# A change to a kernel

A Trainium2 kernel in raw Bass. Each change is traced through the code before it is run; then its result is given, and at the end why.

## The inputs

From the reference program:

~~~python
D_MODEL = 1024
BATCH = 1
SEQ = 512
DEPTH = 2
N_MIXERS = 2
N_A_LAYERS = (DEPTH + 1) // 2
N_B_LAYERS = DEPTH // 2
EPS = 1e-6
HG_HEADS = 6
HG_KDIM = 128
HG_VDIM = 128
HG_CHUNK = 64
HG_F = HG_HEADS * HG_KDIM
HG_V = HG_HEADS * HG_VDIM
MLA_HEADS = 6
MLA_Q_LORA = 384
MLA_KV_LORA = 256
MLA_NOPE = 128
MLA_ROPE = 64
MLA_QK = MLA_NOPE + MLA_ROPE
MLA_VDIM = 128
ROPE_THETA = 10000.0
Q_BLOCK = 128
MEM_LEN = 256
MEM_HEADS = 4
MEM_HDIM = 64
MEM_W = MEM_HEADS * MEM_HDIM
MIX_W = 768
OUT_W = MIX_W + MEM_W
HG_IN_W = 2 * HG_F + 2 * HG_V + MEM_W
MLA_IN_W = MLA_Q_LORA + MLA_KV_LORA + MLA_ROPE + MEM_W
D_FF = 2816
CONV_W = 3
DEPTH_2 = 1
CTX_LEN = 256
GRID_W = 64
W_CONV = 512
W_FNO = 512
N_FGROUPS = 4
N_HEADS = 8
HEAD_DIM = 64
W_ATTN = N_HEADS * HEAD_DIM
WIN_H = 8
WIN_W = 16
Q_BLOCK_W = 16
K_BLOCK_W = 2 * WIN_W
N_BRANCH = 3
NEG_INF = -1e30
D_IN = 4 * W_CONV + 2 * W_FNO + 4 * W_ATTN + N_BRANCH * D_MODEL
KV_LO = 4 * W_CONV + 2 * W_FNO + W_ATTN
def setup_inputs(seed=0):
    out = dict(first_inputs(seed))
    for name, value in second_inputs(seed + 1).items():
        if name != "x":
            out[name + "_2"] = value
    return out
def setup_inputs(seed=0):
    import zlib
    import numpy as np
    out = dict(_drawn_inputs(seed))
    spreads = {}
    factors = {'mix_norm_g': 3.416,
     'ffn_norm_g': 2.847,
     'mem_norm_g': 8.0,
     'mem_q_norm_g': 8.0,
     'mem_k_norm_g': 8.0,
     'conv_b': 2.941,
     'hg_lb_logits': 2.729,
     'hg_out_norm_g': 4.768,
     'mla_qa_norm_g': 8.0,
     'mla_kva_norm_g': 8.0,
     'mla_q_norm_g': 8.0,
     'mla_k_norm_g': 8.0,
     'ctx_2': 8.0,
     'c_ctx_2': 3.944,
     'norm_g_2': 5.454,
     'b_ada_2': 8.0,
     'b_in_2': 8.0,
     'b_conv_2': 64.0,
     'rpb_2': 200.0,
     'w_br_c_2': 2.769}
    for name, (base, spread) in spreads.items():
        noise = np.random.default_rng([zlib.crc32(name.encode()), seed]).standard_normal(out[name].shape)
        drawn = base * np.exp(spread * noise) if base else spread * noise
        out[name] = __import__('jax').numpy.asarray(drawn.astype(out[name].dtype))
    for name, factor in factors.items():
        out[name] = (out[name] * factor).astype(out[name].dtype)
    return out
~~~

## The kernel

This version passes the check below. Parts that the changes do not touch are left out, as marked.

~~~python
from contextlib import ExitStack
import numpy as np
import concourse.bass as bass
from concourse import mybir
from concourse.alu_op_type import AluOpType as ALU
F32, F32R, U32, I32 = mybir.dt.float32, mybir.dt.float32r, mybir.dt.uint32, mybir.dt.int32
ACT = mybir.ActivationFunctionType
AX = mybir.AxisListType.X
P, T, D, KC = 128, 512, 1024, 8
NMEM = 256
FF = 2816
FC = FF // P
HH = 6
SLOT = 2048
DSLOT = 11 * P
EPS = 1e-6
NEG = -1e30
KCS = [0, 8, 24, 32]
S_Z0 = 0
S_M = S_Z0 + 6
S_Z0B = S_M + 4
S_O0 = S_Z0B + 7
S_U0 = S_O0 + 4
S_D0 = S_U0 + 22
S_Z1 = S_D0 + 16
S_UQ = S_Z1 + 4
S_UKV = S_UQ + 3
S_O1 = S_UKV + 3
S_U1 = S_O1 + 4
S_D1 = S_U1 + 22
S_QKV = S_D1 + 16
# ... lines 32 to 42 left out
VEC = [("mix0", 8), ("mix1", 8), ("ffn0", 8), ("ffn1", 8), ("mem0", 8), ("mem1", 8),
       ("cw0", 132), ("cw1", 132), ("cb0", 44), ("cb1", 44), ("bin", 64), ("bada", 24), ("ng2", 8),
       ("fin", 8), ("wc2", 12), ("bc2", 4), ("cc", 16), ("lb", 18), ("hgo", 1), ("qa", 3), ("kva", 2),
       ("qnn", 1), ("qnr", 1), ("knn", 1), ("knr", 1), ("mq0", 1), ("mq1", 1), ("mk0", 1), ("mk1", 1)]
VOFF, _n = {}, 0
for _name, _c in VEC:
# ... lines 49 to 55 stand in the diff
    COFF[_name] = _n
    _n += _c
NC = _n
NC0 = COFF["b64"]
# ... lines 60 to 64 left out
class Chain:
    def __init__(self, eng, sem):
        self.eng, self.sem, self.n = eng, sem, 0
    def __call__(self, ins):
        self.n += 1
        ins.then_inc(self.sem, 1)
        self.eng.wait_ge(self.sem, self.n)
def build(nc, dr, out):
    KB = 1024
    base = 16512
    RAW, WHI, WLO, HR, XT, CONST, SCR, WORK = (base + KB * k for k in (0, 16, 32, 48, 80, 96, 106, 118))
    def at(name, off, shape, dt=F32):
        return nc.alloc_sbuf_tensor_at(name, shape, dt, offset=off)
    wraw = at("wraw", RAW, [P, 2, SLOT])
    whi = at("whi", WHI, [P, 2, SLOT], F32R)
    wlo = at("wlo", WLO, [P, 2, SLOT], F32R)
    hh = at("hh", HR, [P, KC, T], F32R)
    hl = at("hl", HR + 16 * KB, [P, KC, T], F32R)
    xT = at("xT", XT, [P, KC, T])
    con = at("con", CONST, [P, NC])
    vec = at("vec", CONST + 4 * ((NC + 7) // 8 * 8), [P, NV])
    so = CONST + 4 * ((NC + 7) // 8 * 8) + 4 * ((NV + 7) // 8 * 8)
    small = at("small", so, [P, 176])
    rstdn = at("rstdn", so + 176 * 4, [P, T])
    assert so + 176 * 4 + 2 * KB <= SCR, so + 176 * 4 + 2 * KB - SCR
    scr = at("scr", SCR, [P, 4, T])
    km1 = at("km1", SCR + 8 * KB, [P, 2, NMEM])
    vm1 = at("vm1", SCR + 10 * KB, [P, 2, NMEM])
    sqacc, rstd = scr[:, 0, :], scr[:, 1, :]
    tb = [scr[:, 2, :], scr[:, 3, :]]
    def w(name, kb, shape, dt=F32):
        return at(name, WORK + int(kb * KB), shape, dt)
# ... lines 97 to 102 stand in the diff
    msq = w("msq", 68, [P, 3, NMEM])
    mtok = w("mtok", 76, [P, 2, D])
    sqx, rstd2 = w("sqx", 76, [P, T]), w("rstd2", 78, [P, T])
    hq, hk, hb, hgate = (w(n, k, [P, HH, T]) for n, k in (("hq", 0), ("hk", 12), ("hb", 24), ("hgate", 36)))
    hv = w("hv", 48, [P, 4, HH * P])
# ... lines 108 to 156 left out
    ytok = w("ytok", 16, [P, 4, D])
    ps = nc.alloc_psum_tensor("ps", [P, 8, T], F32)
    def cc(name, a=0, n=None):
        return con[:, COFF[name] + a:COFF[name] + a + (n or dict(CON)[name])]
    def vv(name, j=0, n=1):
        return vec[:, VOFF[name] + j:VOFF[name] + j + n]
# ... lines 163 to 172 stand in the diff
        raw_ready = [sem("raw_ready0"), sem("raw_ready1")]
# ... lines 174 to 180 stand in the diff
        nx_hi, nx_lo, f_sc = sem("nx_hi"), sem("nx_lo"), sem("f_sc")
        t_ready, thi_ready, split_done = sem("t_ready"), sem("thi_ready"), sem("split_done")
        yn_ready, hn_sq, hn_mm, hn_rstd, hn_done = (sem(n) for n in ("yn_ready", "hn_sq", "hn_mm", "hn_rstd", "hn_done"))
        ch_act, ch_dve = sem("ch_act"), sem("ch_dve")
        f_acc, f_tap, f_conv, f_silu, f_g, f_hi, f_lo = (sem(n) for n in ("f_acc", "f_tap", "f_conv", "f_silu", "f_g", "f_hi", "f_lo"))
        g_act, g_dve = sem("g_act"), sem("g_dve")
        lv_k, lv_q, lv_t, lv_mm, lv_cp = (sem(n) for n in ("lv_k", "lv_q", "lv_t", "lv_mm", "lv_cp"))
# ... lines 188 to 193 stand in the diff
        bm_ready, ctx_used = sem("bm_ready"), sem("ctx_used")
        w_sc, w_mx, w_ex, w_pn, w_tp, w_pt, w_pv, w_o = (
            sem(n) for n in ("w_sc", "w_mx", "w_ex", "w_pn", "w_tp", "w_pt", "w_pv", "w_o"))
        pos_in, rp_d, rp_a, rot_mm, rot_rd, kq_ready = (sem(n) for n in ("pos_in", "rp_d", "rp_a", "rot_mm", "rot_rd", "kq_ready"))
        q_act = sem("q_act")
        ctx_in, b_in, dft_in = sem("ctx_in"), sem("b_in"), sem("dft_in")
        vt_c, vt_tr, vt_ev = sem("vt_c"), sem("vt_tr"), sem("vt_ev")
        df_mm, df_ev, df_w = sem("df_mm"), sem("df_ev"), sem("df_w")
# ... lines 202 to 209 stand in the diff
        Q_H2 = Q_Y1 + 8
        Q_CTX = Q_H2 + 8
        Q_BC = Q_CTX + 8
# ... lines 213 to 234 left out
        def units(kind):
            if kind == "mem":
                return [(2, h // 2, h % 2 == 1 and tt == 3) for h in range(4) for tt in range(4)]
            return [(i + 1, h, i == 3) for h in range(HH) for i in range(4)]
        def fill_bank(m):
# ... lines 240 to 246 stand in the diff
                wd = src.shape[1]
                sp.dma_start(wraw[:, s % 2, 0:wd], src).then_inc(raw_ready[s % 2], 16)
            def load_many(s0, n, dram):
                wd = dram.shape[2]
                i0 = 0
                while s0 + i0 < 2 or (n - i0) % 2:
                    load(s0 + i0, dram[i0])
                    i0 += 1
                with sp.Fori(0, (n - i0) // 2) as i:
                    for u in range(2):
                        s = s0 + i0 + u
# ... lines 258 to 264 stand in the diff
                sp.wait_ge(y_ev, 4 * q + 4)
                sp.dma_start(out.rearrange("a (t p) d -> p (a t) d", p=P)[:, :, q * T:(q + 1) * T],
                             ytok[:, :, q * T:(q + 1) * T]).then_inc(out_done, 16)
            sp.wait_ge(out_done, 32)
        @block.tensor
        def _(pe):
            mm = nc.tensor.matmul
# ... lines 272 to 281 left out
            def first_slot(S, q, ready=split_done, xh=hh, xl=hl):
                pe.wait_ge(lo_ready, S + 1)
                for k in range(8):
                    pe.wait_ge(ready, q + k + 1)
                    for b in range(2):
                        o, w_ = ps[:, 2 * (S % 2) + b, :], wv(S % 2, 256, off=b * P)
                        mm(o, w_(0, k), xh[:, k, :], start=(k == 0), stop=False)
                        mm(o, w_(0, k), xl[:, k, :], start=False, stop=False)
                        last = mm(o, w_(1, k), xh[:, k, :], start=False, stop=(k == 7))
                last.then_inc(used, 1)
# ... lines 292 to 295 left out
            def slot_loop(S, n, body, lead=1, q=None, early=False, raw=None):
                if raw is None:
                    pe.wait_ge(emptied, S - 1 if early else S)
                i0 = n % 2
                if raw is not None:
                    raw_slot(S, *raw)
                    pe.wait_ge(emptied, S)
                    pe.wait_ge(lo_ready, S + 2)
                    body((S + 1) % 2).then_inc(used, 1)
                    i0 = 2
                elif q is not None:
                    first_slot(S, q)
                    if not i0:
                        pe.wait_ge(lo_ready, S + 2)
                        body((S + 1) % 2).then_inc(used, 1)
                        i0 = 2
                elif i0:
                    pe.wait_ge(lo_ready, S + 1)
                    body(S % 2).then_inc(used, 1)
                m = (n - i0) // 2
                if m == 0:
                    return
                if m == 1:
                    for u in range(2):
                        s = S + i0 + u
                        pe.wait_ge(emptied, max(s - lead, S - 1 if early else S))
                        pe.wait_ge(lo_ready, s + 1)
                        body(s % 2).then_inc(used, 1)
                    return
                with pe.Fori(0, m) as i:
                    for u in range(2):
                        s = S + i0 + u
                        pe.wait_ge(emptied, 2 * i + (s - lead))
                        pe.wait_ge(lo_ready, 2 * i + (s + 1))
                        body(s % 2).then_inc(used, 1)
            def plain(par, act=None, K=8):
# ... lines 332 to 334 left out
                return last
            def ada_slot(a):
                if a >= 4:
# ... lines 338 to 349 stand in the diff
                    last = nc.tensor.transpose(ps[:, 4 + n % 2, tt * P:(tt + 1) * P], xtok[:, tt, n * P:(n + 1) * P], cc("ident"))
                last.then_inc(tr, 1)
            def norm_sum(n):
                pe.wait_ge(sq_added, 8 * n + 7)
                mm(ps[:, 7, :], cc("ones"), sqacc, start=True, stop=False)
                pe.wait_ge(sq_ready, 8 * n + 8)
                mm(ps[:, 7, :], cc("ones"), tb[1], start=False, stop=True).then_inc(sum_ready, 1)
            def out_slots(S, q, early=False, xh=hh, xl=hl):
                def body(par):
                    return plain(par, lambda a, k: (xh, xl)[a][:, k, :])
                pe.wait_ge(emptied, S - 1 if early else S)
                first_slot(S, q, xh=xh, xl=xl)
                slot_loop(S + 1, 2, body, early=early)
                s = S + 3
                pe.wait_ge(emptied, s - 1)
                pe.wait_ge(lo_ready, s + 1)
# ... lines 366 to 380 stand in the diff
                for j in range(4):
# ... lines 382 to 404 stand in the diff
                s = S_M + 2 * l
                pe.wait_ge(split_done, Q_MEM + 8 * l + 8)
                pe.wait_ge(emptied, s - 1)
                pe.wait_ge(lo_ready, s + 1)
                for b in range(2):
                    last = three(ps[:, 2 * (s % 2), b * NMEM:(b + 1) * NMEM], wv(s % 2, 256, off=b * P), act, 8)
# ... lines 411 to 413 left out
                pe.wait_ge(lo_ready, s + 1)
# ... lines 415 to 421 left out
            def hn_sums(r, mats):
                if r >= 2:
                    pe.wait_ge(hn_rstd, r - 1)
                for j, m in enumerate(mats):
# ... lines 426 to 428 left out
                    mm(ps[:, 4 + r % 2, :], lhs, rhs, start=(j == 0), stop=(j == len(mats) - 1)).then_inc(hn_mm, 1)
# ... lines 430 to 441 left out
            for k in range(8):
# ... lines 443 to 454 left out
                if b == 0:
                    pe.wait_ge(emptied, s)
                    pe.wait_ge(lo_ready, s + 1)
# ... lines 458 to 466 left out
                    last = nc.tensor.transpose(ps[:, n % 2, c * P:(c + 1) * P], hk[:, n, c * P:(c + 1) * P], cc("ident"))
# ... lines 468 to 510 left out
                            last = nc.tensor.transpose(ps[:, b, j * P:(j + 1) * P], prs[kind][:, u % 3, j * P:(j + 1) * P], cc("ident"))
# ... lines 512 to 520 left out
            def mem_attention(l, q, kmm, vmm):
                def scores(n, b):
                    h, tt = n // 4, n % 4
# ... lines 524 to 531 left out
                prs["mem"] = (pr0, pr1)[l]
                r = (H_QM0, H_QM1)[l]
                attention("mem", (A_M0, A_M1)[l], (G_M0, G_M1)[l], scores, pv, lambda: pe.wait_ge(hn_done, r + 2))
            pts = [pt0, pt1]
# ... lines 536 to 542 stand in the diff
                        s = S_D + 2 * n
                        pe.wait_ge(emptied, 4 * i + (s - 2))
                        for hf in range(2):
                            pe.wait_ge(lo_ready, 4 * i + (s + hf + 1))
                            if n == 0 and hf == 1:
                                pe.wait_ge(f_lo, 22 * layer + 22)
                            par = (s + hf) % 2
                            for k in range(11):
                                for m, (a, b) in enumerate(((0, 0), (0, 1), (1, 0))):
                                    last = mm(ps[:, 4 + n, :], (whi, wlo)[a][:, par, k * P:(k + 1) * P],
                                              (gh, gl)[b][:, 11 * hf + k, :],
# ... lines 554 to 560 stand in the diff
            def uq(par):
                for b in range(3):
                    last = three(ps[:, uq_bank(par, b), :], wv(par, 384, off=b * P), hv_(), 3)
                return last
            slot_loop(S_UQ, 3, uq)
# ... lines 566 to 578 left out
            def rotate(n, x):
                if n:
                    pe.wait_ge(rot_rd, n)
                mm(ps[:, 6, :], cc("rot"), x, start=True, stop=True).then_inc(rot_mm, 1)
            pe.wait_ge(kq_ready, 1)
            pe.wait_ge(emptied, S_O1)
            rotate(0, z1[:, 5, :])
            def k_sums(h):
# ... lines 587 to 590 left out
                mm(ps[:, 4 + r % 2, :], *half(0, sqk[:])(0), start=False, stop=True).then_inc(hn_mm, HN_IN[r])
# ... lines 592 to 602 left out
            def mla_scores(n, b):
                h, i = n // 4, n % 4
                r = slice(64 * (h % 2), 64 * (h % 2) + 64)
                wd = (i + 1) * P
# ... lines 607 to 626 left out
                    last = nc.tensor.transpose(ps[:, 4 + n % 2, j * P:(j + 1) * P], ctok[:, mt, k * P:(k + 1) * P], cc("ident"))
# ... lines 628 to 650 left out
            for u in range(2):
# ... lines 652 to 656 left out
                for j in (2 * u, 2 * u + 1):
                    pe.wait_ge(vt_c, j + 1)
                    for q in range(3):
# ... lines 660 to 662 left out
                        for i in range(4 if q < 2 else 2):
                            src = vtmp[:, j % 2, (4 * q + i) * P:(4 * q + i + 1) * P] if q < 2 else wvc[:, j, i * P:(i + 1) * P]
                            last = nc.tensor.transpose(ps[:, 6 + n % 2, i * P:(i + 1) * P], src, cc("ident"))
# ... lines 666 to 700 left out
                            last = nc.tensor.transpose(ps[:, 6 + e, c * P:(c + 1) * P], pr2[:, e, c * P:(c + 1) * P], cc("ident"))
# ... lines 702 to 740 left out
            for n in range(8):
# ... lines 742 to 744 left out
                for i in range(2):
                    tt = 2 * q + i
# ... lines 747 to 767 left out
                    last = nc.tensor.transpose(ps[:, k % 2, tt * P:(tt + 1) * P], yT[:, k, tt * P:(tt + 1) * P], cc("ident"))
                last.then_inc(y_tr, 1)
        @block.gpsimd
        def _(pool):
            def lo(s, i=None, wd=SLOT):
                n = s + 1 if i is None else 2 * i + (s + 1)
                pool.wait_ge(hi_ready, n)
                nc.gpsimd.tensor_tensor(wlo[:, s % 2, 0:wd], wraw[:, s % 2, 0:wd], whi[:, s % 2, 0:wd].bitcast(F32),
                                        ALU.subtract).then_inc(lo_ready, 1)
            def lo_many(s0, n, wd=SLOT):
                if n % 2:
                    lo(s0, wd=wd)
                s0 += n % 2
                if n < 2:
                    return
# ... lines 783 to 788 stand in the diff
            for k in range(1, 8):
                h = 1 << k - 1
# ... lines 791 to 828 left out
        def _(act):
            A = nc.scalar.activation
            link = Chain(act, ch_act)
            state = {"conv": 0, "q": 0, "ada": False}
            act.dma_start(con[:, 0:NC0], dr["con"][:, 0:NC0]).then_inc(c_in, 16)
            act.dma_start(vec[:], dr["vec"]).then_inc(v_in, 16)
            def load_ada(a):
# ... lines 836 to 846 stand in the diff
                if s >= 2 or i is not None:
                    act.wait_ge(used, k * step + (s - 1))
                act.wait_ge(raw_ready[s % 2], k * (16 * h) + 16 * (s // 2 + 1))
                wd = DSLOT if i is None and (S_D0 <= s < S_Z1 or S_D1 <= s < S_QKV) else SLOT
                A(whi[:, s % 2, 0:wd], wraw[:, s % 2, 0:wd], ACT.Copy).then_inc(hi_ready, 1)
            def conv_upto(n):
                while state["conv"] <= min(n, NS - 1):
                    conv(state["conv"])
                    state["conv"] += 1
            def hi(dst, src=None, wd=T):
                q = state["q"]
                act.wait_ge(t_ready, q + 1)
                A(dst, (src if src is not None else tb[q % 2])[:, 0:wd], ACT.Copy).then_inc(thi_ready, 1)
                state["q"] += 1
            def hi_x(g, k):
                A(hh[:, k, :], xT[:, k, :], ACT.Copy, scale=vv(g, k)).then_inc(nx_hi, 1)
            def squares(n, wait, ks=range(8)):
                for k in ks:
                    wait(k)
                    i = 8 * n + k
                    if i >= 2:
                        act.wait_ge(sq_added, i - 1)
                    A(tb[k % 2], xT[:, k, :], ACT.Square).then_inc(sq_ready, 1)
            def rnorm(i, src, dst, scale, eps):
                act.wait_ge(sum_ready, i + 1)
# ... lines 872 to 903 stand in the diff
                conv_upto(5 + l)
                for k in range(8):
                    hi(mh[l][:, k, :], wd=NMEM)
# ... lines 907 to 939 left out
            A(hq[:], hq[:], ACT.Silu).then_inc(g_act, 1)
# ... lines 941 to 946 left out
            act.wait_ge(emptied, S_O0)
            A(hgate[:], hgate[:], ACT.Silu).then_inc(g_act, 1)
            nc.scalar.preload_act_table_set("natural_log_exp_and_others")
            hn_pipe([(H_HG + h, lambda h=h: hn_sq_(H_HG + h, [(lambda: act.wait_ge(ho_cp, h + 1), hA[:, h, :])]), 1.0 / P, cc("e1"),
# ... lines 951 to 953 left out
            def attention(kind, U0, G0, prb, evac, pvbuf, xh, chunk):
                us = units(kind)
                for n in range(len(us) + 4):
                    if n < len(us):
                        u = U0 + n
                        wd = us[n][0] * P
# ... lines 960 to 964 left out
                    if 2 <= n < len(us) + 2:
# ... lines 966 to 971 left out
                        dst, src = evac(m, ps[:, (7, 3)[u % 2], :])
# ... lines 973 to 975 left out
            def mem_att(l):
                def evac(m, b):
                    h, tt = m // 4, m % 4
# ... lines 979 to 982 left out
            def out_proj(S, n, g=None):
                conv_upto(S + 1)
                conv_upto(S + 2)
                for j in range(4):
                    conv_upto(S + j + 1)
                    for k in (2 * j, 2 * j + 1):
                        i = 8 * n + k
                        if k == 6:
                            act.wait_ge(half_taken, n // 2 + 1)
                        else:
                            act.wait_ge(emptied, S + j + 1)
                        if g:
                            hi_x(g, k)
                        act.wait_ge(sq_added, i - 1)
                        A(tb[k % 2], xT[:, k, :], ACT.Square).then_inc(sq_ready, 1)
                state["conv"] += S + 5 < NS
# ... lines 999 to 1024 left out
            def ffn_down(S, n, g=None):
                for k in range(8):
                    for j in (1, 2):
                        conv_upto(S + 2 * k + j)
                    act.wait_ge(emptied, S + 2 * k + 2)
                    if g:
                        hi_x(g, k)
                    i = 8 * n + k
                    act.wait_ge(sq_added, i - 1)
                    A(tb[k % 2], xT[:, k, :], ACT.Square).then_inc(sq_ready, 1)
                state["conv"] += 1
# ... lines 1036 to 1113 left out
            for j in range(4):
# ... lines 1115 to 1122 left out
                for cb in range(4):
                    src = wvr[:, j, :].rearrange("p (r c) -> p r c", c=64)[:, :, KCS[cb]:KCS[cb] + 32]
# ... lines 1125 to 1201 left out
        def _(dve):
            V = nc.vector
            TT, TS, STT = V.tensor_tensor, V.tensor_scalar, V.scalar_tensor_tensor
            link = Chain(dve, ch_dve)
            state = {"q": 0, "pend": None}
            def flush():
                if state["pend"] is None:
                    return
                q, src, dh, dl = state["pend"]
                dve.wait_ge(thi_ready, q + 1)
                TT(dl, src, dh.bitcast(F32), ALU.subtract).then_inc(split_done, 1)
                state["pend"] = None
            def split(emit, dh, dl, src=None, wd=T):
                q = state["q"]
                t = (src if src is not None else tb[q % 2])[:, 0:wd]
                if q >= 2:
                    dve.wait_ge(split_done, q - 1)
                emit(t).then_inc(t_ready, 1)
                state["q"] += 1
                flush()
                state["pend"] = (q, t, dh, dl)
            def add_sq(n, k):
# ... lines 1224 to 1231 left out
                else:
                    V.tensor_copy(sqacc, tb[k % 2]).then_inc(sq_added, 1)
            def add_msq(buf, n, k):
                i = 8 * n + k
                dve.wait_ge(msq_ready, i + 1)
                if k:
                    dve.wait_ge(msq_added, i)
# ... lines 1239 to 1261 stand in the diff
                return ps[:, 2 * (s % 2) + b, :]
            def copy(dst, src):
                return TS(dst, src, 1.0, None, ALU.mult)
            def hn_apply(r, ops):
                dve.wait_ge(hn_rstd, r + 1)
                for n, (dst, src, g) in enumerate(ops):
                    ins = STT(out=dst, in0=src, scalar=g, in1=rst(r), op0=ALU.mult, op1=ALU.mult)
                ins.then_inc(hn_done, 1)
            def take_z0(s):
                j = s - S_Z0 if s < S_M else s - S_Z0B + 6
# ... lines 1272 to 1316 stand in the diff
                V.tensor_copy((km0, km1)[l][:].rearrange("p a b -> p (a b)"), bank(s, 0)).then_inc(emptied, 1)
                empty(s + 1)
                V.tensor_copy((vm0, vm1)[l][:].rearrange("p a b -> p (a b)"), bank(s + 1, 0)).then_inc(emptied, 1)
            for l in range(2):
                kk = (km0, km1)[l][:].rearrange("p a b -> p (a b)")
                hn_apply(H_KM + l, [(kk, kk, vv(f"mk{l}"))])
# ... lines 1323 to 1326 left out
            TT(e3, l3, mxl.unsqueeze(1).to_broadcast([P, 3, HH]), ALU.subtract).then_inc(g_dve, 1)
# ... lines 1328 to 1339 left out
            TS(hk[:], hb[:], -1.0, 1.0, ALU.mult, ALU.add).then_inc(g_dve, 1)
# ... lines 1341 to 1344 left out
            for k in range(8):
                for hf in range(2):
                    dve.wait_ge(lv_mm, 2 * k + hf + 1)
                    if k == 0:
# ... lines 1349 to 1353 left out
                        STT(out=q, in0=q, scalar=SC, in1=hb[:, 3 * hf:3 * hf + 3, :], op0=ALU.mult, op1=ALU.mult).then_inc(lv_q, 1)
# ... lines 1355 to 1362 left out
                    src = ps[:, 3 * hf:3 * hf + 3, :].rearrange("p a t -> p (a t)").rearrange("p (c g t) -> p c g t", c=12, t=2 * h)[:, :, :, h:2 * h]
                    dst = hA[:, 3 * hf:3 * hf + 3, :].rearrange("p a t -> p (a t)").rearrange("p (c g t) -> p c g t", c=12, t=2 * h)[:, :, :, h:2 * h]
                    V.copy_predicated(dst, msk.unsqueeze(1).to_broadcast([P, 12, n, h]), src).then_inc(lv_cp, 1)
# ... lines 1366 to 1397 left out
            def attention(kind, U0, G0, prb, consume):
                us = units(kind)
                for n in range(len(us) + 4):
                    if n < len(us):
                        u = U0 + n
                        wd = us[n][0] * P
# ... lines 1404 to 1406 left out
                    if 1 <= n < len(us) + 1:
                        u = U0 + n - 1
                        wd = us[n - 1][0] * P
# ... lines 1410 to 1412 left out
                        TS(x, x, rc[:, u % 4:u % 4 + 1], None, ALU.mult).then_inc(pn_ready, 1)
# ... lines 1414 to 1423 left out
            def round_slot(s):
                dve.wait_ge(used, s - 1)
                dve.wait_ge(sq_ready, sq_count[s])
                dve.wait_ge(raw_ready[s % 2], 16 * (s // 2 + 1))
                V.tensor_copy(whi[:, s % 2, :], wraw[:, s % 2, :]).then_inc(hi_ready, 1)
            sq_count = {S_O0 + 5: 16, S_D0 + 17: 24, S_O1 + 5: 32, S_D1 + 17: 40}
            def out_proj(S, n, gate=None, nx=None, g=None):
                def use(k):
                    if g:
                        lo_x(nx, g, k)
                    add_sq(n, k)
                def update(s, k):
                    x = xT[:, k, :]
                    if gate is None:
                        return TT(x, x, bank(s, k % 2), ALU.add)
                    return STT(out=x, in0=bank(s, k % 2), scalar=gate(k), in1=x, op0=ALU.mult, op1=ALU.add)
                for j in range(3):
                    empty(S + j)
                    update(S + j, 2 * j)
                    update(S + j, 2 * j + 1).then_inc(emptied, 1)
                    for k in (2 * j - 2, 2 * j - 1):
                        if k >= 0:
                            use(k)
                for k in (4, 5):
                    use(k)
                dve.wait_ge(half_used, n // 2 + 1)
                update(S + 3, 6).then_inc(half_taken, 1)
                use(6)
                empty(S + 3)
                update(S + 3, 7).then_inc(emptied, 1)
# ... lines 1454 to 1460 stand in the diff
                dve.wait_ge(rstd_ready, 2 * layer + 3)
                with dve.Fori(0, 11) as i:
                    for u in range(2):
# ... lines 1464 to 1469 left out
                        TT(pa, pa, rstdn[:], ALU.mult).then_inc(f_sc, 1)
                        TT(pb, pb, rstdn[:], ALU.mult).then_inc(f_sc, 1)
# ... lines 1472 to 1487 left out
                        TT(gl[:].rearrange("p c t -> p (c t)")[:, sl_], a,
                           gh[:].rearrange("p c t -> p (c t)")[:, sl_].bitcast(F32), ALU.subtract).then_inc(f_lo, 1)
            def ffn_down(S, n, nx=None, g=None):
                def use(k):
                    if g:
                        lo_x(nx, g, k)
                    add_sq(n, k)
                dve.wait_ge(f_lo, 22 * (n // 2))
                for k in range(8):
                    empty(S + 2 * k + 1)
                    x = xT[:, k, :]
                    TT(x, x, ps[:, 4 + k % 2, :], ALU.add).then_inc(emptied, 2)
                    if k:
                        use(k - 1)
# ... lines 1502 to 1508 stand in the diff
            link(TS(ang, ang, cc("inv"), None, ALU.mult))
            for j in range(2):
                n_, r_ = rtmp[:, 1, :], posf[:, j, :]
                link(TS(n_, ang, 1.0 / TWO_PI, 0.25 * j, ALU.mult, ALU.add))
                link(TS(n_, n_, MAGIC, -MAGIC, ALU.add, ALU.add))
                link(STT(out=r_, in0=n_, scalar=-C1, in1=ang, op0=ALU.mult, op1=ALU.add))
# ... lines 1515 to 1518 left out
                TS(r_, r_, 3.1415925, -3.1415925, ALU.min, ALU.max).then_inc(rp_d, 1)
            dve.wait_ge(rstd_ready, 4)
# ... lines 1521 to 1535 left out
            TS(z1[:, 5, :], z1[:, 5, :], vv("knr"), None, ALU.mult).then_inc(kq_ready, 1)
# ... lines 1537 to 1558 left out
            for n in range(2 * HH):
# ... lines 1560 to 1569 left out
                STT(out=x[:, h, :], in0=x[:, h, :], scalar=vv(g), in1=rst(r), op0=ALU.mult, op1=ALU.mult).then_inc(hn_done, 1)
                if n in (2, 4, 6):
                    rope(mqr[:, n // 2 - 1, :], mqr[:, n // 2 - 1, :], n // 2)
            for j in range(2):
                hn_apply(H_QM1 + j, [(z1[:, 6 + j, :], z1[:, 6 + j, :], vv("mq1"))])
            attention("mla", A_MLA, G_MLA, pr1, take(0, oh1, ol1))
# ... lines 1576 to 1582 stand in the diff
                dve.wait_ge(rstd_ready, i)
                for k in range(8):
                    def emit(t):
                        link(STT(out=t, in0=src[:, k, :], scalar=gsc[:, 2 * k + c:2 * k + c + 1], in1=rs, op0=ALU.mult, op1=ALU.mult))
                        return TS(t, t, mod[:, 2 * k + c:2 * k + c + 1], None, ALU.add)
                    split(emit, dh[:, k, :], dl[:, k, :], wd=wd)
                flush()
            norm_mod(6, xT, rstd, 8, 0, hh, hl, T)
            def ctx_in_half(half):
                for n in (2 * half, 2 * half + 1):
                    dve.wait_ge(tr, 12 + n + 1)
                    V.tensor_copy(ctxT[:, 2 * n:2 * n + 2, :].rearrange("p a b -> p (a b)"), ps[:, 4 + n % 2, :]).then_inc(ev, 1)
# ... lines 1595 to 1599 left out
            B_AX, B_AB, B_AC, B_AZ, B_FU, B_FZ, B_Q, B_K, B_V, B_CZ, B_GA, B_GF, B_GC = 0, 4, 8, 12, 16, 20, 24, 28, 32, 36, 40, 48, 56
# ... lines 1601 to 1638 left out
            def take_fill(i):
                empty(W_FILL + i)
                for b in range(2):
                    dst, bb = (wcz[:, 2 + b, :], B_CZ + 2 + b) if i == 0 else (sgc[i - 1][:, b, :], B_GC + 2 * (i - 1) + b)
# ... lines 1643 to 1767 left out
            dve.wait_ge(rstd_ready, 8)
            for k in range(8):
                STT(out=yT[:, k, :], in0=xT[:, k, :], scalar=vv("fin", k), in1=rstd, op0=ALU.mult, op1=ALU.mult).then_inc(yn_ready, 1)
# ... lines 1771 to 1783 left out
def constants():
# ... lines 1785 to 1794 left out
    for cb in range(4):
# ... lines 1796 to 1798 left out
        c["winmask"][:, cb * 32:(cb + 1) * 32] = np.where((kc >= lo[:, None]) & (kc < lo[:, None] + 16), 0, NEG)
    for l in range(7):
# ... lines 1801 to 1806 stand in the diff
def layout(i):
    d = {"x": i["x"], "mem": i["mem"], "pos": i["positions"], "ctx": i["ctx_2"]}
    mk, z = i["w_mem_kv"], slots(i["hg_w_in"][0], 8, 256)
    d["w0"] = np.concatenate([z[:6], slots(mk[0], 8, 256), slots(mk[1], 8, 256), z[6:9], z[12:13], z[9:12]])
# ... lines 1811 to 1854 left out
def kernel(**inputs):
# ... lines 1856 to 1858 left out
    arrays, dr = {}, {}
    for name, a in layout({k: np.asarray(v) for k, v in inputs.items()}).items():
        a = np.ascontiguousarray(a)
        arrays["in_" + name] = a
        dr[name] = nc.dram_tensor("in_" + name, a.shape, mybir.dt.from_np(a.dtype), kind="ExternalInput").ap()
# ... lines 1864 to 1866 left out
~~~

## The check

Each version is built for the chip and then run in the instruction-level simulator with its race detector on. The run must end, and the outputs must be finite and agree with the reference within bounds. A version can fail by a data race, a semaphore race, a deadlock, NaN or inf, wrong values, a read of memory that it has not written, or a refusal by the build. The simulator fills memory that was never written with NaN and refuses most reads of bytes that still belong to an earlier tile.

## Change 1, to the kernel above

~~~diff
--- before.py
+++ after.py
@@ -49,7 +49,7 @@
     VOFF[_name] = _n
     _n += _c
 NV = _n
-CON = [("ones", 128), ("ident", 128), ("inv", 1), ("e1", 1), ("e64", 1), ("e192", 1), ("b64", 128), ("rot", 128), ("causal", 128), ("winmask", 128),
+CON = [("ones", 128), ("ident", 128), ("inv", 1), ("e1", 1), ("e64", 1), ("e192", 1), ("sel", 2), ("b64", 128), ("rot", 128), ("causal", 128), ("winmask", 128),
        ("lvl", 448)]
 COFF, _n = {}, 0
 for _name, _c in CON:
@@ -97,6 +97,7 @@
     xtok = w("xtok", 0, [P, 4, D])
     ada = w("ada", 24, [P, 3, SLOT])
     arow = w("arow", 48, [P, 12, 256])
+    cspad = w("cspad", 74, [P, 8, 32])
     mh = [w(f"mh{l}", 24 + 16 * l, [P, KC, NMEM], F32R) for l in range(2)]
     ml = [w(f"ml{l}", 32 + 16 * l, [P, KC, NMEM], F32R) for l in range(2)]
     memT = w("memT", 60, [P, KC, NMEM])
@@ -163,10 +164,10 @@
     nmx, sm, rc = small[:, 0:4], small[:, 4:8], small[:, 8:12]
     lbt, oml = small[:, 12:18], small[:, 18:24]
     lbx = small[:, 24:48]
-    cs = small[:, 48:64]
     mod = small[:, 64:112]
     gsc = small[:, 112:128]
     chunk_decay = small[:, 128:152]
+    rtok = small[:, 152:156]
     with ExitStack() as ctx:
         def sem(name):
             return ctx.enter_context(nc.semaphore(name))
@@ -174,7 +175,8 @@
         hi_ready, lo_ready = sem("hi_ready"), sem("lo_ready")
         used = sem("used")
         emptied = sem("emptied")
-        x_in, v_in, c_in, k_in, m_in = (sem(n) for n in ("x_in", "v_in", "c_in", "k_in", "m_in"))
+        x_in = [sem(f"x_in{i}") for i in range(4)]
+        v_in, c_in, k_in, m_in = (sem(n) for n in ("v_in", "c_in", "k_in", "m_in"))
         tr, ev = sem("tr"), sem("ev")
         sq_ready, sq_added, sum_ready, rstd_ready = sem("sq_ready"), sem("sq_added"), sem("sum_ready"), sem("rstd_ready")
         msq_ready, msq_added = sem("msq_ready"), sem("msq_added")
@@ -188,6 +190,7 @@
         st_tr, st_tc, st_kv, st_s = (sem(n) for n in ("st_tr", "st_tc", "st_kv", "st_s"))
         ho_mm, ho_cp = sem("ho_mm"), sem("ho_cp")
         ada_in = [sem(f"ada_in{i}") for i in range(3)]
+        cs_zero = sem("cs_zero")
         ada_used, ada_cs, ada_row, ada_t, mod_ready = (sem(n) for n in ("ada_used", "ada_cs", "ada_row", "ada_t", "mod_ready"))
         sc_ready, mx_ready, ex_ready, pn_ready, tp_ready, pt_ready, pv_done, o_read = (
             sem(n) for n in ("sc_ready", "mx_ready", "ex_ready", "pn_ready", "tp_ready", "pt_ready", "pv_done", "o_read"))
@@ -202,8 +205,7 @@
         half_used, half_taken = sem("half_used"), sem("half_taken")
         y_tr, y_ev, out_done = sem("y_tr"), sem("y_ev"), sem("out_done")
         block = ctx.enter_context(nc.Block())
-        Q_H0 = 0
-        Q_MEM = Q_H0 + 8
+        Q_MEM = 0
         Q_Y0 = Q_MEM + 16
         Q_C1 = Q_Y0 + 8
         Q_Y1 = Q_C1 + 5
@@ -240,7 +242,9 @@
             return ps[:, m % 3, :]
         @block.sync
         def _(sp):
-            sp.dma_start(xtok[:], dr["x"].rearrange("a (t p) d -> p (a t) d", p=P)).then_inc(x_in, 16)
+            def load_x(q):
+                sp.dma_start(xtok[:, :, 256 * q:256 * q + 256],
+                             dr["x"].rearrange("a (t p) d -> p (a t) d", p=P)[:, :, 256 * q:256 * q + 256]).then_inc(x_in[q], 16)
             def load(s, src):
                 if s >= 2:
                     sp.wait_ge(lo_ready, s - 1)
@@ -258,7 +262,18 @@
                         src = dram[bass.ds(2 * i + (i0 + u), 1), :, :].rearrange("a p n -> (a p) n")
                         sp.wait_ge(lo_ready, 2 * i + (s - 1))
                         sp.dma_start(wraw[:, s % 2, 0:wd], src).then_inc(raw_ready[s % 2], 16)
-            load_many(0, S_O0, dr["w0"])
+            load_x(0)
+            load_x(1)
+            load(0, dr["w0"][0])
+            load_x(2)
+            load_x(3)
+            load(1, dr["w0"][1])
+            with sp.Fori(0, (S_O0 - 3) // 2) as i:
+                for u in range(2):
+                    src = dr["w0"][bass.ds(2 * i + (2 + u), 1), :, :].rearrange("a p n -> (a p) n")
+                    sp.wait_ge(lo_ready, 2 * i + (1 + u))
+                    sp.dma_start(wraw[:, u, :], src).then_inc(raw_ready[u], 16)
+            load(S_O0 - 1, dr["w0"][S_O0 - 1])
             for s0, dram in ((S_O0, "w0b"), (S_D0, "wd0"), (S_Z1, "w1"), (S_D1, "wd1"), (S_QKV, "w2")):
                 load_many(s0, dr[dram].shape[0], dr[dram])
             for q in range(2):
@@ -338,12 +353,14 @@
                     pe.wait_ge(ada_row, a // 2 - 1)
                 pe.wait_ge(ada_in[a % 3], 16 * (a // 3 + 1))
                 for k in range(8):
-                    last = mm(ps[0:2, 6 + a // 2 % 2, a % 2 * 256:a % 2 * 256 + 256], cs[:, 2 * k:2 * k + 2],
-                              ada[:, a % 3, k * 256:(k + 1) * 256], start=(k == 0), stop=(k == 7))
+                    g = 32 * (k % 4)
+                    last = mm(ps[g:g + 32, 6 + a // 2 % 2, a % 2 * 256:a % 2 * 256 + 256], cspad[:, k, :],
+                              ada[:, a % 3, k * 256:(k + 1) * 256], start=(k < 4), stop=(k >= 4))
                 last.then_inc(ada_used, 1)
             pe.wait_ge(c_in, 16)
-            pe.wait_ge(x_in, 16)
             for n in range(8):
+                if n % 2 == 0:
+                    pe.wait_ge(x_in[n // 2], 16)
                 if n >= 2:
                     pe.wait_ge(ev, n - 1)
                 for tt in range(4):
@@ -366,15 +383,13 @@
                 for b in range(2):
                     three(ps[:, 2 * (s % 2) + b, :], wv(s % 2, 256, off=b * P),
                           lambda a, k: (xh, xl)[a][:, k, :], 8).then_inc((half_used, used)[b], 1)
-            norm_sum(0)
-            pe.wait_ge(ada_cs, 1)
-            ada_slot(0)
             def mid_slot(s):
                 if s > 1:
                     pe.wait_ge(emptied, s - 1)
                 pe.wait_ge(lo_ready, s + 1)
                 plain(s % 2).then_inc(used, 1)
-            first_slot(S_Z0, Q_H0)
+            first_slot(S_Z0, 0, nx_lo)
+            norm_sum(0)
             pe.wait_ge(m_in, 16)
             for n in range(4):
                 pe.wait_ge(ev, 8 + n - 1)
@@ -382,23 +397,30 @@
                     k, mt = 2 * n + j // 2, j % 2
                     last = nc.tensor.transpose(ps[:, 4 + n % 2, j * P:(j + 1) * P], mtok[:, mt, k * P:(k + 1) * P], cc("ident"))
                 last.then_inc(tr, 1)
-            for a in range(1, 4):
+            pe.wait_ge(ada_cs, 1)
+            for a in range(2):
                 ada_slot(a)
             mid_slot(1)
             pe.wait_ge(msq_added, 8)
             mm(ps[:, 4, 0:NMEM], cc("ones"), msq[:, 2, :], start=True, stop=True).then_inc(sum_ready, 1)
+            for a in range(2, 4):
+                ada_slot(a)
+            mid_slot(2)
             for a in range(4, 7):
                 ada_slot(a)
-            mid_slot(2)
-            for a in range(7, 12):
+            mid_slot(3)
+            for a in range(7, 10):
                 ada_slot(a)
-            mid_slot(3)
+            mid_slot(4)
+            for a in range(10, 12):
+                ada_slot(a)
+            mid_slot(5)
+            for tt in range(4):
+                nc.tensor.transpose(ps[:, 5, 48 + tt:49 + tt], rstdn[0:1, tt * P:(tt + 1) * P], cc("ident")[0:1, 0:1])
             pe.wait_ge(ada_row, 6)
             for n in range(24):
-                last = nc.tensor.transpose(ps[:, 5, 2 * n:2 * n + 2], arow[0:2, n // 2, n % 2 * P:n % 2 * P + P], cc("ident")[0:2, 0:2])
+                last = mm(ps[:, 5, 2 * n:2 * n + 2], arow[:, n // 2, n % 2 * P:n % 2 * P + P], cc("sel"), start=True, stop=True)
             last.then_inc(ada_t, 1)
-            mid_slot(4)
-            mid_slot(5)
             def mem_proj(l):
                 def act(a, k):
                     return (mh, ml)[a][l][:, k, :]
@@ -536,7 +558,7 @@
             mem_attention(0, qm0, km0, vm0)
             out_slots(S_O0, Q_Y0, xh=oh0, xl=ol0)
             def ffn(S_U, S_D, layer):
-                slot_loop(S_U, 22, plain, raw=(2 * layer, 2 * layer + 1, S_U - 1))
+                slot_loop(S_U, 22, plain, raw=(2 * layer + 1, 2 * layer + 1, S_U - 1))
                 pe.wait_ge(f_lo, 22 * layer + 11)
                 with pe.Fori(0, 4) as i:
                     for n in range(2):
@@ -554,7 +576,7 @@
                                               start=(hf == 0 and k == 0 and m == 0), stop=(hf == 1 and k == 10 and m == 2))
                             last.then_inc(used, 1)
             ffn(S_U0, S_D0, 0)
-            slot_loop(S_Z1, 4, plain, raw=(1, 2, S_Z1 - 2))
+            slot_loop(S_Z1, 4, plain, raw=(2, 2, S_Z1 - 2))
             hn_sums(H_C1, [whole("ones")] * 3)
             hn_sums(H_C1 + 1, [whole("ones")] * 2)
             pe.wait_ge(split_done, Q_C1 + 3)
@@ -783,6 +805,7 @@
                 with pool.Fori(0, n // 2) as i:
                     for u in range(2):
                         lo(s0 + u, i, wd)
+            nc.gpsimd.memset(cspad[:], 0.0).then_inc(cs_zero, 1)
             lo_many(0, S_M + 4)
             for s in range(S_Z0B, S_Z0B + 5):
                 lo(s)
@@ -836,11 +859,6 @@
                 if a >= 3:
                     act.wait_ge(ada_used, a - 2)
                 act.dma_start(ada[:, a % 3, :], dr["wada"][a]).then_inc(ada_in[a % 3], 16)
-            load_ada(0)
-            act.dma_start(con[:, NC0:NC], dr["con"][:, NC0:NC]).then_inc(k_in, 16)
-            act.dma_start(mtok[:], dr["mem"].rearrange("a (t p) d -> p (a t) d", p=P)).then_inc(m_in, 16)
-            load_ada(1)
-            load_ada(2)
             def conv(s, i=None, step=2):
                 k = 0 if i is None else i
                 h = step // 2
@@ -872,32 +890,39 @@
                 link(A(dst, src, ACT.Ln, bias=eps, scale=scale))
                 A(dst, dst, ACT.Exp, scale=-0.5).then_inc(rstd_ready, 1)
             act.wait_ge(v_in, 16)
-            A(cs, vv("cc", 0, 16), ACT.Silu).then_inc(ada_cs, 1)
+            act.wait_ge(cs_zero, 1)
+            A(cspad[:, :, 0:2], vv("cc", 0, 16).rearrange("p (k c) -> p k c", c=2), ACT.Silu).then_inc(ada_cs, 1)
             nc.scalar.preload_act_table_set("natural_log_exp_and_others")
             act.wait_ge(c_in, 16)
-            squares(0, lambda k: act.wait_ge(ev, k + 1), range(4))
+            def x_chunk(k):
+                act.wait_ge(ev, k + 1)
+                hi_x("mix0", k)
+            squares(0, x_chunk, range(4))
             conv_upto(0)
-            squares(0, lambda k: act.wait_ge(ev, k + 1), range(4, 8))
-            rnorm(0, ps[:, 7, :], rstd, 1.0 / D, cc("e1"))
-            for k in range(8):
-                hi(hh[:, k, :])
-            load_ada(3)
+            act.dma_start(con[:, NC0:NC], dr["con"][:, NC0:NC]).then_inc(k_in, 16)
+            act.dma_start(mtok[:], dr["mem"].rearrange("a (t p) d -> p (a t) d", p=P)).then_inc(m_in, 16)
+            for a in range(3):
+                load_ada(a)
+            squares(0, x_chunk, range(4, 8))
             act.wait_ge(k_in, 16)
             conv_upto(1)
+            rnorm(0, ps[:, 7, :], rstdn[:], 1.0 / D, cc("e1"))
             conv_upto(2)
             for n in range(8):
                 act.wait_ge(ev, 8 + n // 2 + 1)
                 if n >= 2:
                     act.wait_ge(msq_added, n - 1)
                 A(msq[:, n % 2, :], memT[:, n, :], ACT.Square).then_inc(msq_ready, 1)
-                if n == 3:
-                    for a in range(4, 7):
-                        load_ada(a)
+            load_ada(3)
+            load_ada(4)
             conv_upto(3)
             rnorm(1, ps[:, 4, 0:NMEM], msq[:, 2, :], 1.0 / D, cc("e1"))
+            load_ada(5)
+            load_ada(6)
+            conv_upto(4)
             for a in range(7, 10):
                 load_ada(a)
-            conv_upto(4)
+            conv_upto(5)
             load_ada(10)
             load_ada(11)
             for l in range(2):
@@ -1239,23 +1264,18 @@
                     TT(buf[:, 2, :], buf[:, 2, :], buf[:, k % 2, :], ALU.add).then_inc(msq_added, 1)
                 else:
                     V.tensor_copy(buf[:, 2, :], buf[:, k % 2, :]).then_inc(msq_added, 1)
+            def lo_x(nx, g, k):
+                dve.wait_ge(nx_hi, 8 * nx + k + 1)
+                STT(out=hl[:, k, :], in0=xT[:, k, :], scalar=vv(g, k), in1=hh[:, k, :].bitcast(F32),
+                    op0=ALU.mult, op1=ALU.subtract).then_inc(nx_lo, 1)
             for n in range(8):
                 dve.wait_ge(tr, n + 1)
                 V.tensor_copy(xT[:, n, :], ps[:, 4 + n % 2, :]).then_inc(ev, 1)
                 if n >= 1:
+                    lo_x(0, "mix0", n - 1)
                     add_sq(0, n - 1)
+            lo_x(0, "mix0", 7)
             add_sq(0, 7)
-            def lo_x(nx, g, k):
-                dve.wait_ge(nx_hi, 8 * nx + k + 1)
-                STT(out=hl[:, k, :], in0=xT[:, k, :], scalar=vv(g, k), in1=hh[:, k, :].bitcast(F32),
-                    op0=ALU.mult, op1=ALU.subtract).then_inc(nx_lo, 1)
-            def norm_h(i, g):
-                dve.wait_ge(rstd_ready, i)
-                for k in range(8):
-                    split(lambda t: STT(out=t, in0=xT[:, k, :], scalar=vv(g, k), in1=rstd, op0=ALU.mult, op1=ALU.mult),
-                          hh[:, k, :], hl[:, k, :])
-                flush()
-            norm_h(1, "mix0")
             def empty(s):
                 dve.wait_ge(used, s + 1)
             def bank(s, b):
@@ -1272,45 +1292,50 @@
                 empty(s)
                 if 6 <= j < 9:
                     for q in range(2):
-                        last = V.tensor_copy(hv[:, 2 * q:2 * q + 2, (j - 6) * 256:(j - 5) * 256],
-                                             bank(s, q).rearrange("p (a b) -> p a b", b=256))
+                        for a in range(2):
+                            last = TS(hv[:, 2 * q + a, (j - 6) * 256:(j - 5) * 256], bank(s, q)[:, 256 * a:256 * a + 256],
+                                      rtok[:, 2 * q + a:2 * q + a + 1], None, ALU.mult)
                 else:
                     dst, n = (hq, 0) if j < 3 else (hk, 6) if j < 6 else (qm0, 18) if j < 10 else (hgate, 20)
                     for b in range(2):
-                        last = V.tensor_copy(dst[:, 2 * j + b - n, :], bank(s, b) if j < 6 else ps[:, 6 + b, :])
+                        last = TT(dst[:, 2 * j + b - n, :], bank(s, b) if j < 6 else ps[:, 6 + b, :], rstdn[:], ALU.mult)
                 last.then_inc(emptied, 1)
             def ada_rows(r):
                 dve.wait_ge(ada_used, 2 * r + 2)
-                V.tensor_copy(arow[0:2, 2 * r:2 * r + 2, :].rearrange("p a b -> p (a b)"), ps[0:2, 6 + r % 2, :]).then_inc(ada_row, 1)
+                V.tensor_copy(arow[:, 2 * r:2 * r + 2, :].rearrange("p a b -> p (a b)"), ps[:, 6 + r % 2, :]).then_inc(ada_row, 1)
             for n in range(4):
                 dve.wait_ge(tr, 8 + n + 1)
                 V.tensor_copy(memT[:, 2 * n:2 * n + 2, :].rearrange("p a b -> p (a b)"), ps[:, 4 + n % 2, :]).then_inc(ev, 1)
+            dve.wait_ge(rstd_ready, 1)
             take_z0(0)
             ada_rows(0)
             for k in range(8):
                 add_msq(msq, 0, k)
+            take_z0(1)
             ada_rows(1)
-            take_z0(1)
+            take_z0(2)
             ada_rows(2)
-            take_z0(2)
+            take_z0(3)
             ada_rows(3)
             ada_rows(4)
+            take_z0(4)
             ada_rows(5)
-            take_z0(3)
+            dve.wait_ge(rstd_ready, 2)
+            for l in range(2):
+                for k in range(8):
+                    split(lambda t: STT(out=t, in0=memT[:, k, :], scalar=vv(f"mem{l}", k), in1=msq[:, 2, :],
+                                        op0=ALU.mult, op1=ALU.mult), mh[l][:, k, :], ml[l][:, k, :], wd=NMEM)
+                flush()
+                if l == 0:
+                    take_z0(5)
             dve.wait_ge(ada_t, 1)
+            link(V.tensor_copy(rtok, ps[:, 5, 48:52]))
             link(TT(mod.rearrange("p (n c) -> p n c", c=2), ps[:, 5, 0:48].rearrange("p (n c) -> p n c", c=2),
                     vv("bada", 0, 24).unsqueeze(2).to_broadcast([P, 24, 2]), ALU.add))
             TS(gsc, mod[:, 16:32], 1.0, None, ALU.add).then_inc(mod_ready, 1)
             dve.wait_ge(mod_ready, 1)
             link(TT(gsc.rearrange("p (n c) -> p n c", c=2), gsc.rearrange("p (n c) -> p n c", c=2),
                     vv("ng2", 0, 8).unsqueeze(2).to_broadcast([P, 8, 2]), ALU.mult))
-            dve.wait_ge(rstd_ready, 2)
-            for l in range(2):
-                for k in range(8):
-                    split(lambda t: STT(out=t, in0=memT[:, k, :], scalar=vv(f"mem{l}", k), in1=msq[:, 2, :],
-                                        op0=ALU.mult, op1=ALU.mult), mh[l][:, k, :], ml[l][:, k, :], wd=NMEM)
-                flush()
-                take_z0(4 + l)
             for l in range(2):
                 s = S_M + 2 * l
                 empty(s)
@@ -1454,7 +1479,7 @@
                 use(7)
                 if S + 5 < NS:
                     round_slot(S + 5)
-            out_proj(S_O0, 1, nx=0, g="ffn0")
+            out_proj(S_O0, 1, nx=1, g="ffn0")
             def ffn_up(S, layer):
                 cw = VOFF[f"cw{layer}"]
                 b0 = 22 * layer
@@ -1502,7 +1527,7 @@
                 use(7)
                 round_slot(S + 17)
             ffn_up(S_U0, 0)
-            ffn_down(S_D0, 2, 1, "mix1")
+            ffn_down(S_D0, 2, 2, "mix1")
             dve.wait_ge(pos_in, 16)
             link(V.tensor_copy(rtmp[:, 0, :], posi[:]))
             ang = rtmp[:, 0, :]
@@ -1576,7 +1601,7 @@
             flush()
             attention("mem", A_M1, G_M1, pr1, take(6, oh1, ol1))
             flush()
-            out_proj(S_O1, 3, nx=2, g="ffn1")
+            out_proj(S_O1, 3, nx=3, g="ffn1")
             ffn_up(S_U1, 1)
             ffn_down(S_D1, 4)
             def norm_mod(i, src, rs, K, c, dh, dl, wd):
@@ -1801,6 +1826,8 @@
         h = 64 >> l
         t = np.arange(64)
         c["lvl"][:, 64 * l:64 * l + 64] = i[:, None] // h == 2 * (t // h)[None, :]
+    for g in range(4):
+        c["sel"][32 * g, 0] = c["sel"][32 * g + 1, 1] = 1
     c["inv"][:, 0] = np.float32(10000.0) ** (-(i % 32).astype(np.float32) / np.float32(32))
     c["e1"][:], c["e64"][:], c["e192"][:] = EPS, 64 * EPS, 192 * EPS
     return np.concatenate([c[n] for n, _ in CON], axis=1)
~~~

### Trace

1. Inventory, in diff order.
- `CON` gains `sel` (2 columns, before `b64`).
- `cspad` [P,8,32] is added at WORK+74 KiB.
- `cs` goes; `rtok` is `small[:,152:156]`.
- `x_in` becomes four semaphores; `cs_zero` is added; `Q_MEM` becomes 0.
- SP loads x in quarters, interleaved with w0 slots.
- `ada_slot` writes four 32-partition groups of banks 6/7.
- PE waits on x per quarter; the first slot uses `nx_lo`; `norm_sum(0)` comes after it; the ada slots are spread out.
- PE adds four transposes of `rstdn` into bank 5, columns 48..51. The 24 small operations on `arow` become matmuls with `sel`, and now follow `mid_slot(5)`.
- The raw indices move by one.
- Pool memsets `cspad`. ACT writes it, runs `hi_x("mix0")`, and has its loads reordered.
- DVE runs `lo_x(0, ...)`, scales slot results by `rstdn`/`rtok`, copies all of `arow`, and moves the memory split ahead of the `ada_t` wait.
- The `nx` arguments rise by one; `sel` is filled.

2. Space. `NC` was 256+4+512+448 = 1220 and is now 1222. Both round up to 1224, so `vec` and `small` stay put. `cspad` is 1024 bytes at 74..75 KiB; `msq` ends at 71 and `mtok` starts at 76. Buffers in the omitted lines 108 to 156 cannot be checked against it. `cc("sel")` lies below `NC0`, so `c_in` covers it.

3. SP slots. S_O0 = 17. Slots 0 and 1 are direct. The Fori runs (17-3)//2 = 7 trips: trip 0 loads 2 and 3 with waits 1 and 2, trip 3 loads 8 and 9 with waits 7 and 8, trip 6 loads 14 and 15 with waits 13 and 14. Then `load(16)` waits for 15. These equal s-1 throughout.

4. x and the first slot. Quarter q holds columns 256q..256q+255, chunks 2q and 2q+1; PE waits `x_in[n // 2]` at even n, which covers its reads. ACT at k waits ev k+1, writes `hh` and raises nx_hi to k+1. DVE at n raises ev to n+1, then `lo_x(n-1)` waits nx_hi n. For n=1 that needs only ev 1, for n=4 ev 4, and chunk 7 closes after the loop with nx_hi 8. `first_slot` waits nx_lo k+1, which reaches 8. No cycle.

5. Is `ada_slot` accumulation sound? k=0..3 start groups at partitions 0, 32, 64, 96; k=4..7 add to the same quadrants. The Trainium skill's PSUM page says `first_mm` clears one bank over the quadrants written, so no quadrant disturbs another, and the other half's group (a even) is complete before a odd starts. `cspad` columns 2..31 are zero by the memset, and ACT waits cs_zero before writing columns 0..1. `sel` adds rows 32g and 32g+1, all of which `arow` now holds. Values work out.

6. Does ada row 1 (a=2,3) overwrite bank 7 before ACT reads the norm sum there? PE reaches a=2 after `msq_added >= 8`. DVE reaches those adds after `rstd_ready >= 1`, which ACT gives after its Ln read of bank 7. Ordered.

7. Deadlock around the reordered loads. load_ada(3) needs ada_used 1, from a=0. `conv(3)` needs used 2, from `mid_slot(1)`. load_ada(5), (6) need 3 and 4, from a=2, 3; a=3 uses a buffer loaded already. `mid_slot(2)` needs emptied 1. load_ada(7..9) need 5..7, from a=4..6. a=8 needs ada_row 3, given after `take_z0(2)`. `conv(5)` needs used 4, from `mid_slot(3)`. load_ada(10), (11) need 8 and 9. a=10 needs ada_row 4, after `take_z0(3)`. `mid_slot(5)` needs emptied 4. All are met; no cycle.

8. Raw indices. mix0 uses nx 0, ffn0 1, mix1 2, ffn1 3. PE has `2 * layer + 1` = 1 and 3, and 2 for S_Z1. They agree. `Q_MEM = 0` matches the first split now being memory.

9. `rstdn` transposes: PE reads `rstdn` after emptied 4. `take_z0(3)` gave that increment after DVE saw rstd_ready 1, so the read is ordered. Bank 5's earlier memory chunk was copied before `take_z0(0)`, so it is free too. Columns 48..51 are disjoint from 0..47, and a later start clears bits, not data.

10. The moved memory split: what bytes does it write? `mh[l]` lies at 24+16l and `ml[l]` at 32+16l, 8 KiB each. So mh0 is 24..32, ml0 32..40, mh1 40..48, ml1 48..56. `ada` is 24..48, and `ada_rows(5)` waited ada_used 12, so mh0, ml0 and mh1 are free. But `arow` is 12 KiB at 48..60, and `ml[1][:, k, :]` occupies exactly `arow[:, k, :]` for k=0..7.

11. Is PE finished with `arow` when ml1 is written? PE order is `mid_slot(5)` (used becomes 6), four transposes, `pe.wait_ge(ada_row, 6)`, then 24 matmuls reading `arow[:, n // 2, ...]`, the last with `.then_inc(ada_t, 1)`. DVE order is split l=0, `take_z0(5)` waiting used 6, split l=1, and only then `dve.wait_ge(ada_t, 1)`. The removed text had that wait before both splits.

12. Can another wait cover it? For l=1, k=0 DVE emits into `tb[0]` after split_done 7, and ACT does `conv_upto(6)` with used >= 5, then `hi(mh[1][:, 0, :])` after t_ready 9. During k=1 the flush waits `thi_ready >= 9` and runs `TT(dl, src, ...)` into ml1 chunk 0. None of t_ready, thi_ready or split_done comes from PE, and used 6 precedes the `arow` reads. Chunk 4 (read at n=8, 9) and chunk 7 (n=14, 15) stand the same way. PE's in-order completion puts these matmuls after `mid_slot(5)`, not before DVE's write. The write of ml1 and the PE read of `arow` have no ordering in either direction.

13. Would timing hide it? Often the small matmuls may finish first, since DVE has two 512-wide operations to do. That is an accident of speed, and a detector that follows semaphores sees the pair as unordered on every schedule.

14. Remaining: `rtok` is copied after ada_t, which covers the transposes, and is linked before `take_z0(S_Z0B)`. `hv` at 48..60 is written later by the same route as before. Any omitted use of `small[:,152:156]` cannot be judged.

15. Weighing: values, counts and queues agree. The one fault is the `ml[1]` write over `arow`, moved ahead of the `ada_t` wait that used to protect it. The forecast is a data race report between DVE's subtract into ml1 and PE's matmul reads of `arow`; wrong values would follow only if DVE overtook PE.

Verdict before the run: it fails with a data race (chance of passing: 6 in 100).

### Result

The version failed with a data race.

~~~text
RaceCondition: Single-core race (core 0)
WRITE(ml1_69) without proper synchronization with prior op READ(arow_64) which is PE instruction #440, but this WRITE is only synchronized with PE instructions through #435.
Prior Instruction I-830 :  PE Matmult wait:S[ada_row]>=6 out=[dt.float32@ps_set+2560:[[4096, 128], [1, 2]]] in=[dt.float32@con_55_set+260:[[1222, 128], [1, 2]], dt.float32@arow_64_set:[[3072, 128], [1, 128]]] start_tensor_calc=True stop_tensor_calc=True tile_size=(128, 128) tile_position=(0, 0) 
Current Instruction I-8841 : DVE TensorTensor wait:S[thi_ready]>=9 out=[dt.float32r@ml1_69_set:[[2048, 128], [1, 256]]] in=[dt.float32@scr_59_set+1024:[[2048, 128], [1, 256]], dt.float32@mh1_67_set:[[2048, 128], [1, 256]]] op=AluOpType.subtract  update:S[split_done]++1
~~~

## Trying a fix

Step 11 found it. PE #440 is the n=0 `sel` matmul reading `arow`. #435 ends `mid_slot(5)`, and the four transposes lie between. I-8841 is the `ml1` chunk 0 subtract at `thi_ready` 9. The `ada_t` wait must come before the l=1 split.

~~~diff
--- before.py
+++ after.py
@@ -1329,5 +1329,5 @@
                 if l == 0:
                     take_z0(5)
-            dve.wait_ge(ada_t, 1)
+                    dve.wait_ge(ada_t, 1)
             link(V.tensor_copy(rtok, ps[:, 5, 48:52]))
             link(TT(mod.rearrange("p (n c) -> p n c", c=2), ps[:, 5, 0:48].rearrange("p (n c) -> p n c", c=2),
~~~

After the indent, DVE takes slot 5 and waits for `ada_t` before any l=1 write, so all 24 reads of `arow` precede `ml1`. No cycle: `ada_t` needs emptied 4, lo_ready 6 and ada_row 6, all raised without the l=1 split. Counts and bytes stay the same, and `rtok` is still copied after the wait. The risk left is a hidden second fault, in left-out users of `cspad` or `small` bytes, or in later reuse of `rstdn`. Chance of passing: 87 in 100.

The patched version passed the check.

The run confirms that waiting for `ada_t` before the l=1 split removes the race, and that no second fault shows in this check; the patched version was not run on a chip. The patch cures the fault and gives up only the overlap of that split with PE's `arow` reads. "The `ada_t` wait must come before the l=1 split" is too strict: an `arow` placed off the bytes of `ml[1]` needs no such wait.

## Why change 1 failed

In the starting kernel `dve.wait_ge(ada_t, 1)` stood before both memory splits, so every PE read of `arow` was over before `ml[1]` was written on its bytes. The rule comes from the Trainium skill's "Trainium Architecture — The Big Picture": engines run in parallel and order only through semaphores. A chip is exposed to a real overwrite of the modulation rows; whether DVE would win was not run.

The trace in hindsight. The forecast was right. Steps 10 to 12 decided it, and they hold: the shared bytes, the late `ada_t` wait and the subtract that waits only for `thi_ready`. The result confirms that nothing orders chunk 0's write behind the n = 0 read. It does not test step 13's remark that the matmuls often finish first. Steps 2 and 14 left buffers in omitted lines open; the patched version, which keeps `cspad` and `rtok` where they are, settles those for this check.

To carry over. When a change moves a wait later past writes, list the buffers at the same offsets as those written and check that each one's last read or write on another engine is still covered by an earlier wait; here the `ada_t` wait also protected `arow` from `ml[1]`.
